# A change to a kernel

A Trainium2 kernel in raw Bass. Each change is traced through the code before it is run; then its result is given, and at the end why.

## The inputs

From the reference program:

~~~python
D_MODEL = 2048
BATCH = 1
SEQ = 512
DEPTH = 1
CHUNK = 64
Q_BLOCK = 128
SB_HEADS = 8
SB_HEAD_DIM = 128
SB_WIDTH = SB_HEADS * SB_HEAD_DIM
SA_HEADS = 8
SA_HEAD_DIM = 128
SA_WIDTH = SA_HEADS * SA_HEAD_DIM
IDX_HEADS = 16
IDX_DIM = 64
TOPK_MAX = 256
RMS_EPS = 1e-6
IN_WIDTH = 4 * SB_WIDTH + 4 * SA_WIDTH + IDX_HEADS * IDX_DIM + IDX_DIM + IDX_HEADS + 2 * D_MODEL
kernel_name = "hybrid_stickbreak_dsa_gated_block"
_drawn_inputs = setup_inputs
def setup_inputs(seed: int = 0) -> dict:
    key = jax.random.key(seed)
    ks = jax.random.split(key, 7)
    x = jax.random.normal(ks[0], (BATCH, SEQ, D_MODEL), jnp.float32)
    norm_gain = 1.0 + 0.01 * jax.random.normal(ks[1], (DEPTH, D_MODEL), jnp.float32)
    w_in = jax.random.normal(ks[2], (DEPTH, D_MODEL, IN_WIDTH), jnp.float32) * D_MODEL ** -0.5
    w_branch_sb = jax.random.normal(ks[3], (DEPTH, SB_WIDTH, D_MODEL), jnp.float32) * SB_WIDTH ** -0.5
    w_branch_sa = jax.random.normal(ks[4], (DEPTH, SA_WIDTH, D_MODEL), jnp.float32) * SA_WIDTH ** -0.5
    w_out = jax.random.normal(ks[5], (DEPTH, D_MODEL, D_MODEL), jnp.float32) * D_MODEL ** -0.5
    final_norm_gain = 1.0 + 0.01 * jax.random.normal(ks[6], (D_MODEL,), jnp.float32)
    return {"x": x, "norm_gain": norm_gain, "w_in": w_in, "w_branch_sb": w_branch_sb,
            "w_branch_sa": w_branch_sa, "w_out": w_out, "final_norm_gain": final_norm_gain}
def setup_inputs(seed=0):
    import zlib
    import numpy as np
    out = dict(_drawn_inputs(seed))
    spreads = {}
    factors = {'norm_gain': 3.462, 'final_norm_gain': 5.574}
    for name, (base, spread) in spreads.items():
        noise = np.random.default_rng([zlib.crc32(name.encode()), seed]).standard_normal(out[name].shape)
        drawn = base * np.exp(spread * noise) if base else spread * noise
        out[name] = __import__('jax').numpy.asarray(drawn.astype(out[name].dtype))
    for name, factor in factors.items():
        out[name] = (out[name] * factor).astype(out[name].dtype)
    return out
~~~

## The kernel

This version passes the check below. Parts that the changes do not touch are left out, as marked.

~~~python
from contextlib import ExitStack
import concourse.bass as bass
from concourse import mybir
D_MODEL, SEQ = 2048, 512
HEADS, HD = 8, 128
IDX_HEADS, IDX_DIM = 16, 64
TOPK = min(256, SEQ // 4)
EPS = 1e-6
P = 128
QT = SEQ // P
KT = D_MODEL // P
CW = 512
NS = KT // 2
RING = 4
# ... lines 15 to 22 left out
C_QIX, C_SB, C_SA, C_GATE, C_BRANCH, C_OUT, C_END = 0, 2, 10, 18, 26, 30, 34
C_LAST = C_END - 1
SHARED = 3
# ... lines 26 to 34 left out
def build(nc, x, norm_gain, w_in, w_branch_sb, w_branch_sa, w_out, final_gain, out):
    F, R, I = mybir.dt.float32, mybir.dt.float32r, mybir.dt.int32
# ... lines 37 to 46 left out
    TILE = 4 * SEQ
    region("u_hi", KT * TILE)
    region("u_lo", KT * TILE)
    region("area", 32 * TILE)
    region("stage", 2 * 2 * TILE)
    region("w_hi", RING * 2 * TILE)
    region("w_lo", RING * 2 * TILE)
# ... lines 54 to 59 left out
    u_hi = at("u_hi", [KT, SEQ], R, place["u_hi"])
    u_lo = at("u_lo", [KT, SEQ], R, place["u_lo"])
    hres = at("hres", [QT, D_MODEL], F, place["u_hi"])
    area = at("area", [32, SEQ], F, place["area"])
    area_r = at("area_r", [32, SEQ], R, place["area"])
    xs = at("xs", [QT, D_MODEL], F, place["area"])
    stage = at("stage", [2, 2, CW], F, place["stage"])
    w_hi = at("w_hi", [RING, 2, CW], R, place["w_hi"])
    w_lo = at("w_lo", [RING, 2, CW], R, place["w_lo"])
# ... lines 69 to 78 left out
    ixw = at("ixw", [KT, KW], F, work + 6 * TILE)
    ixw_hi = at("ixw_hi", [KT, KW], R, work + 6 * TILE + 4 * KT * KW)
    ixw_lo = at("ixw_lo", [KT, KW], R, work + 6 * TILE + 8 * KT * KW)
    junk = at("junk", [D_MODEL], F, place["u_lo"] + 12 * TILE)
    gain_rows = at("gain_rows", [P], F, place["late"])
    blank = at("blank", [CW], R, place["late"] + 4 * P)
    rstd_row = at("rstd_row", [SEQ], F, place["late"] + 4 * P + 4 * CW)
# ... lines 86 to 96 left out
    fgain = at("fgain", [D_MODEL], F, place["far"])
    junk2 = at("junk2", [2, CW], F, place["far"] + 4 * D_MODEL)
    assert place["far"] + 4 * D_MODEL + 8 * CW <= top[0]
    hg_last = at("hg_last", [QT, CW], F, work + 12 * TILE)
    last_hi = at("last_hi", [KT - 2 * SHARED, CW], R, place["u_lo"])
    last_lo = at("last_lo", [KT - 2 * SHARED, CW], R, work)
# ... lines 103 to 106 left out
    before = at("before", [P], F, place["const"] + 12 * P)
# ... lines 108 to 116 left out
    gain = small("gain", [KT])
    top8 = small("top8", [8])
    ss, var, root, rinv, tmp, rstd = [small(n, [QT]) for n in ("ss", "var", "root", "rinv", "tmp", "rstd")]
    nmax, psum_p, pinv = [small(n, [QT]) for n in ("nmax", "psum_p", "pinv")]
    slope = small("slope", [HEADS])
    ssq = small("ssq", [QT, 4])
    early = small("early", [QT])
    proj = [nc.alloc_psum_tensor(f"proj{i}", [P, CW], F) for i in range(4)]
    attn = [nc.alloc_psum_tensor(f"attn{i}", [P, CW], F) for i in range(4)]
    kw_bank = attn[3]
# ... lines 127 to 130 left out
    def turn_bank(k):
        return attn[k] if k < HEAD_START else attn[(k - HEAD_START) % TURN_BANKS]
# ... lines 133 to 136 left out
    def raw_u(k):
        return by_tile(area[:, 24 + k, :]) if k < KT // 2 else xs[:, :, P * k - D_MODEL // 2:P * k - D_MODEL // 2 + P]
# ... lines 139 to 146 left out
    out_rows = out[0].rearrange("(i p) d -> i p d", p=P)
    def sem(name):
        return nc.alloc_semaphore(name)
    strip_loaded = [sem("strip_loaded0"), sem("strip_loaded1")]
    strip_hi, strip_lo, strip_used = sem("strip_hi"), sem("strip_lo"), sem("strip_used")
    proj_done, proj_free = sem("proj_done"), sem("proj_free")
    x_loaded = [sem(f"x_loaded{p}") for p in range(NS)]
    gain_loaded, ixw_loaded, consts, masks = sem("gain_loaded"), sem("ixw_loaded"), sem("consts"), sem("masks")
    sumsq, norm_step, rooted = sem("sumsq"), sem("norm_step"), sem("rooted")
    cols_ready, cols_turned, row_ready = sem("cols_ready"), sem("cols_turned"), sem("row_ready")
    first_hi, first_lo = sem("first_hi"), sem("first_lo")
    raw_ready, raw_scaled, un_hi_ready, un_lo_ready = (
        sem("raw_ready"), sem("raw_scaled"), sem("un_hi_ready"), sem("un_lo_ready"))
    gain_turned, gain_ready, blank_ready = sem("gain_turned"), sem("gain_ready"), sem("blank_ready")
    xt_done, u_hi_ready, u_lo_ready = sem("xt_done"), sem("u_hi_ready"), sem("u_lo_ready")
    ixw_hi_ready, ixw_lo_ready, kw_done, kw_scaled = sem("ixw_hi_ready"), sem("ixw_lo_ready"), sem("kw_done"), sem("kw_scaled")
    kix_hi_ready, kix_lo_ready = sem("kix_hi_ready"), sem("kix_lo_ready")
    wix_turned, wix_step, wix_ready, dist_ready, far_ready = sem("wix_turned"), sem("wix_step"), sem("wix_ready"), sem("dist_ready"), sem("far_ready")
    qix_hi_ready = sem("qix_hi_ready")
    dots_done, relu_ready, relu_used, pick_step = sem("dots_done"), sem("relu_ready"), sem("relu_used"), sem("pick_step")
    og_free, qk_hi, qk_lo, v_hi, v_lo = sem("og_free"), sem("qk_hi"), sem("qk_lo"), sem("v_hi"), sem("v_lo")
    z_done, z_masked, e_step, e_ready, sp_ready = sem("z_done"), sem("z_masked"), sem("e_step"), sem("e_ready"), sem("sp_ready")
    hide_ready = sem("hide_ready")
    sp_summed, lw_ready, w_ready = sem("sp_summed"), sem("lw_ready"), sem("w_ready")
    w_low, av_done = sem("w_low"), sem("av_done")
    gate_exp, silu_step, o_ready, o_stored = sem("gate_exp"), sem("silu_step"), sem("o_ready"), sem("o_stored")
    lg_ready, max_ready, p_exp, inv_ready, p_ready = sem("lg_ready"), sem("max_ready"), sem("p_exp"), sem("inv_ready"), sem("p_ready")
    squares_turned, moved, pt_hi = sem("squares_turned"), sem("moved"), sem("pt_hi")
    sigmoid_ready = sem("sigmoid_ready")
    o_loaded = [sem(f"o_loaded{i}") for i in range(4)]
    o_first_hi, o_hi, o_lo = sem("o_first_hi"), sem("o_hi"), sem("o_lo")
    branch_sa_done, attn_free, mix_ready, mix_hi, mix_lo = (
        sem("branch_sa_done"), sem("attn_free"), sem("mix_ready"), sem("mix_hi"), sem("mix_lo"))
# ... lines 180 to 190 stand in the diff
        return o_first[:, t, :] if t < 4 else o_in[:, (t - 4) % 8, :]
    def bank_done(eng, c, e, strips=NS, done=proj_done, m=None):
        if e < 3:
            eng.wait_ge(done, (c if m is None else m) * 3 + (e + 1))
        else:
            eng.wait_ge(strip_used, c * NS + strips)
    SA_LOOPS = ((0, 4), (4, 6), (6, HEADS))
    V_LOOP = 4
    block = nc.Block()
    with block:
        @block.sync
        def _(sp):
            def load_x(p):
                sp.dma_start(xs[:, :, 2 * P * p:2 * P * p + 2 * P], x_cols[:, :, 2 * P * p:2 * P * p + 2 * P]
                             ).then_inc(x_loaded[p], 16)
            def load_strip(c, s, src):
                if not (isinstance(c, int) and NS * c + s < 2):
                    sp.wait_ge(strip_lo, c * NS + (s - 1))
                sp.dma_start(stage[:, s % 2, :, :], src).then_inc(strip_loaded[s % 2], 16)
            def load_chunk(c, source, col, moving=False):
                for s in range(NS):
                    load_strip(c, s, source(s)[:, :, ds(col, CW)] if not isinstance(col, int)
                               else source(s)[:, :, col:col + CW])
# ... lines 214 to 219 left out
            def first_strip(s):
                load_strip(C_QIX, s, rows(win)(s)[:, :, COL_QIX:COL_QIX + CW])
# ... lines 222 to 231 left out
            sp.dma_start(ixw[:, :, :], win[:, :, COL_KIX:COL_KIX + KW]).then_inc(ixw_loaded, 16)
            for s in range(4, NS):
                first_strip(s)
            load_chunk(C_QIX + 1, rows(win), COL_QIX + CW)
            def move_squares(c):
                sp.wait_ge(squares_turned, (c + (1 - C_SA)) * QT)
                for a in range(QT):
                    for b in range(QT):
                        sp.dma_start(x_in[SQ * b:SQ * b + SQ, a, :, :], turned[SQ * a:SQ * a + SQ, b, :, :]
                                     ).then_inc(moved, 16)
            with sp.Fori(C_SB, C_SA + 1) as c:
                load_chunk(c, rows(win), c * CW + (COL_SB - C_SB * CW))
            with sp.Fori(C_SA + 1, C_GATE) as c:
                load_chunk(c, rows(win), c * CW + (COL_SB - C_SB * CW), moving=True)
            with sp.Fori(C_GATE, C_BRANCH) as c:
                load_chunk(c, rows(win), c * CW + (COL_GATE - C_GATE * CW), moving=True)
            load_chunk(C_BRANCH, branch_rows, 0, moving=True)
            with sp.Fori(C_BRANCH + 1, C_OUT) as c:
                load_chunk(c, branch_rows, c * CW - C_BRANCH * CW)
# ... lines 251 to 260 stand in the diff
            g = nc.gpsimd
            g.memset(ident[:, :], 0.0).then_inc(consts, 1)
            g.memset(before[:, :], 1.0).then_inc(consts, 1)
            g.memset(neg_one[:, :], -1.0).then_inc(consts, 1)
            pool.wait_ge(consts, 3)
            g.affine_select(out=ident[:, :], in_=ident[:, :], compare_op=ALU.not_equal, fill=1.0,
                            base=0, pattern=[[-1, P]], channel_multiplier=1).then_inc(masks, 1)
            g.affine_select(out=before[:, :], in_=before[:, :], compare_op=ALU.is_gt, fill=0.0,
                            base=0, pattern=[[-1, P]], channel_multiplier=1).then_inc(masks, 1)
            pool.wait_ge(u_lo_ready, KT)
            for i in range(QT):
                g.iota(dist_i[:, OQ[i]:OQ[i] + WQ[i]], pattern=[[-1, WQ[i]]], base=P * i,
                       channel_multiplier=1).then_inc(dist_ready, 1)
            pool.nop(nofuse=True).then_inc(og_free, 1)
            def store_head(hh):
                pool.wait_ge(o_ready, hh + 1)
                pool.dma_start(o_dram[ds(hh, 1)].rearrange("a p s -> p (a s)"), og[:, :]).then_inc(o_stored, 16)
# ... lines 278 to 292 left out
            pool.wait_ge(strip_used, NS * C_OUT)
            pool.dma_start(hres[:, :, :], x[0].rearrange("(i p) d -> p i d", p=P)).then_inc(res_loaded, 16)
            pool.dma_start(fgain[:, :], final_gain.rearrange("(a d) -> a d", a=1).to_broadcast([P, D_MODEL])
                           ).then_inc(fgain_loaded, 16)
        @block.scalar
        def _(act):
            A = nc.scalar.activation
            def split_hi(c, s):
# ... lines 301 to 303 left out
                A(w_hi[:, s % RING, :, :], stage[:, s % 2, :, :], ACT.Copy).then_inc(strip_hi, 1)
# ... lines 305 to 311 left out
            def evacuate(c, dst):
                for e in range(4):
                    bank_done(act, c, e)
                    apart()
                    A(dst(e), proj[e][:, :], ACT.Copy).then_inc(proj_free, 1)
            def evacuate_rows(c, dst):
                for i in range(QT):
# ... lines 319 to 321 left out
                    A(d, proj[i][:, :].rearrange("p (h d) -> p h d", h=4), ACT.Copy).then_inc(proj_free, 1)
            def turned_high(k):
                if k < HEAD_START:
                    act.wait_ge(xt_done, k + 1)
                    A(u_hi[:, k, :], turn_bank(k)[:, :], ACT.Copy, scale=gain[:, k:k + 1]).then_inc(u_hi_ready, 1)
                else:
                    act.wait_ge(raw_ready, k + 1)
                    A(by_tile(u_hi[:, k, :]), raw_u(k), ACT.Copy).then_inc(u_hi_ready, 1)
# ... lines 330 to 332 left out
            def normal_high(p):
                for k in (2 * p, 2 * p + 1):
# ... lines 335 to 337 left out
                    A(by_tile(u_hi[:, k, :]), raw_u(k), ACT.Copy).then_inc(un_hi_ready, 1)
            def sum_of_squares(i, half):
                d = slice(D_MODEL // 2 * half, D_MODEL // 2 * half + D_MODEL // 2)
# ... lines 341 to 345 left out
                A(junk[:, 0:D_MODEL // 2], xs[:, i, d], ACT.Square,
                  accum_out=ssq[:, i, half:half + 1]).then_inc(sumsq, 1)
            act.dma_start(gain_rows[0:KT, :], norm_gain[0].rearrange("(t p) -> t p", p=P)).then_inc(gain_loaded, 16)
            nc.scalar.preload_act_table_set("sqrt_and_others")
            act.wait_ge(gain_turned, 1)
            A(gain[:, :], kw_bank[:, 0:KT], ACT.Copy).then_inc(gain_ready, 1)
# ... lines 352 to 354 left out
            A(w_hi[:, 0, 0, :], stage[:, 0, 0, :], ACT.Copy).then_inc(first_hi, 1)
            turned_high(1)
            A(w_hi[:, 0, 1, :], stage[:, 0, 1, :], ACT.Copy).then_inc(strip_hi, 1)
# ... lines 358 to 362 left out
            def in_first(s):
                def f():
# ... lines 365 to 369 left out
                    elif s == 3:
                        act.wait_ge(norm_step, 2)
                        A(root[:, :], var[:, :], ACT.Sqrt).then_inc(rooted, 1)
                        act.wait_ge(ixw_loaded, 16)
                        A(ixw_hi[:, :, :], ixw[:, :, :], ACT.Copy).then_inc(ixw_hi_ready, 1)
# ... lines 375 to 378 left out
            def in_second(s):
                def f():
                    if s < 6:
                        normal_high(s + 2)
                    if s == 5:
                        act.wait_ge(kw_scaled, 1)
                        for rows_ in HALVES:
                            A(kix_hi[rows_, :], kw_t[0:IDX_DIM, :], ACT.Copy).then_inc(kix_hi_ready, 1)
                    if s == 6:
                        act.wait_ge(dist_ready, QT)
                        A(far[:, :], dist_i[:, :], ACT.Abs).then_inc(far_ready, 1)
                        nc.scalar.preload_act_table_set("natural_log_exp_and_others")
                return f
            for c in range(C_QIX, C_SB):
                chunk(c, [(in_second if c else in_first)(s) for s in range(NS)])
                for e in range(4):
                    bank_done(act, c, e)
                    for par, rows_ in enumerate(HALVES):
                        A(area_r[rows_, 16 + 8 * c + 2 * e + par, :], proj[e][rows_, :],
                          ACT.Copy).then_inc(qix_hi_ready, 1)
            def relu_step(qi, s):
                def f():
                    for h in (2 * s, 2 * s + 1):
# ... lines 402 to 405 left out
                        A(relu[:, n % 2, 0:WQ[qi]], attn[h % 4][:, 0:WQ[qi]], ACT.Relu).then_inc(relu_ready, 1)
# ... lines 407 to 413 left out
            with act.Fori(C_SB + 4, C_SB + 6) as c:
                chunk(c)
                evacuate_rows(c, lambda cols: area[:, ds(c * 4 - 4 * C_SB, 4), cols])
# ... lines 417 to 419 left out
            def stage_qk(hh, q_slot, k_slot):
                def f():
                    act.wait_ge(strip_used, hh * NS + (NS * C_SA - NS + 3))
                    apart()
                    A(qh[:, :], area[:, ds(q_slot, 1), :], ACT.Copy, scale=SCALE).then_inc(qk_hi, 1)
                    A(kh[:, :], area[:, ds(k_slot, 1), :], ACT.Copy).then_inc(qk_hi, 1)
                return f
            def v_high(v_slot):
                A(vh[:, :], area[:, ds(v_slot, 1), :], ACT.Copy).then_inc(v_hi, 1)
            def gate_exp_z(hh, z_slot):
                act.wait_ge(og_free, hh + 1)
                apart()
                A(og[:, :], area[:, ds(z_slot, 1), :], ACT.Exp, scale=-1.0).then_inc(gate_exp, 1)
            def sb_steps(n):
                def e_tile(i):
                    t = eb[:, i, 0:WQ[i]]
                    act.wait_ge(z_masked, n * 4 + i + 1)
                    A(t, attn[i][:, 0:WQ[i]], ACT.Abs).then_inc(e_step, 1)
                    act.wait_ge(e_step, n * 8 + 2 * i + 1)
                    A(t, t, ACT.Exp, scale=-1.0).then_inc(e_step, 1)
                    act.wait_ge(e_step, n * 8 + 2 * i + 2)
                    A(t, t, ACT.Ln, bias=1.0).then_inc(e_ready, 1)
                def weights(i):
                    t = p_sa[:, i, 0:WQ[i]]
                    act.wait_ge(lw_ready, n * 4 + i + 1)
                    A(t, t, ACT.Exp).then_inc(w_ready, 1)
# ... lines 446 to 459 left out
            def turned_high(hh):
                act.wait_ge(moved, (hh + 1) * (16 * QT * QT))
                A(x_hi[:, :, :, :], x_in[:, :, :, :], ACT.Copy).then_inc(pt_hi, 1)
            for first, end in SA_LOOPS:
                with act.Fori(first, end) as n:
# ... lines 465 to 469 left out
                    if first == V_LOOP:
                        evacuate_rows(c, lambda cols: area[:, ds(n, 4, 8), cols])
                    else:
                        evacuate(c, lambda e: area[:, ds(n + 8 * e, 1), :])
            def sa_steps(n, slot):
                hh = n + HEADS
                def probs(i):
                    act.wait_ge(max_ready, n * 4 + i + 1)
                    t = p_sa[:, i, 0:WQ[i]]
                    A(t, t, ACT.Exp, bias=nmax[:, i:i + 1],
                      accum_out=psum_p[:, i:i + 1]).then_inc(p_exp, 1)
# ... lines 481 to 496 left out
            def o_high(ts):
                def f():
                    for t in ts:
                        if t % 4 == 0:
                            act.wait_ge(o_loaded[t // 4], 16)
                        if t == 4:
                            act.wait_ge(strip_used, NS * C_BRANCH)
                        A(u_hi[:, t, :], returned(t), ACT.Copy).then_inc(o_hi, 1)
                return f
            def sigmoid_steps(c):
                def f(e):
                    def g():
                        t = area[:, 8 * (c - C_BRANCH) + 2 * e:8 * (c - C_BRANCH) + 2 * e + 2, :] \
                            if isinstance(c, int) else area[:, ds(c * 8 + (2 * e - 8 * C_BRANCH), 2), :]
                        A(t, t, ACT.Sigmoid).then_inc(sigmoid_ready, 1)
                    return g
                return [f(e) for e in range(4)]
            def mix_high(c):
                for e in range(4):
                    d = c * 4 + (e - 4 * C_BRANCH)
                    act.wait_ge(mix_ready, d + 1)
                    apart()
                    A(area_r[:, ds(d * 2, 1), :], mix[:, e, :], ACT.Copy).then_inc(mix_hi, 1)
            sig = sigmoid_steps(C_BRANCH)
            chunk(C_BRANCH, [o_high(range(4, 8)), o_high(range(8, 12)), sig[0], o_high(range(12, 16)),
                             sig[1], sig[2], sig[3]])
            for e in range(4):
                act.wait_ge(mix_ready, e + 1)
                A(area_r[:, 2 * e, :], mix[:, e, :], ACT.Copy).then_inc(mix_hi, 1)
            with act.Fori(C_BRANCH + 1, C_OUT) as c:
                chunk(c, sigmoid_steps(c))
                mix_high(c)
            def squares(c, tiles=range(QT)):
                m = c - C_OUT
                for i in tiles:
                    act.wait_ge(h_ready, m * 4 + i + 1)
                    src = hres[:, i, CW * m:CW * m + CW] if isinstance(c, int) else hres[:, i, ds(m * CW, CW)]
                    acc = ssq[:, i, m:m + 1] if isinstance(c, int) else ssq[:, i, ds(m, 1)]
                    if 4 * m + i >= 2:
                        act.wait_ge(sq_done, m * 4 + i - 1)
                    A(junk2[:, i % 2, :], src, ACT.Square, accum_out=acc).then_inc(sq_done, 1)
            for c in range(C_OUT, C_LAST):
                chunk(c)
                if c == C_LAST - 1:
                    for s in range(LEAD, SHARED):
                        split_hi(C_LAST, s)
                squares(c)
            for s in range(SHARED, NS):
                t = 2 * (s - SHARED)
# ... lines 546 to 561 stand in the diff
        @block.vector
        def _(dve):
            V = nc.vector
            def split_lo(c, s):
                dve.wait_ge(strip_hi, c * NS + (s + 1))
                V.tensor_tensor(w_lo[:, s % RING, :, :], stage[:, s % 2, :, :],
                                w_hi[:, s % RING, :, :].bitcast(F), ALU.subtract).then_inc(strip_lo, 1)
            def chunk(c, steps=()):
                for s in range(NS):
                    split_lo(c, s + LEAD)
                    if s < len(steps) and steps[s]:
                        steps[s]()
            def rsqrt(cols, k, first, between=()):
                between = list(between)
                def step(ins):
                    ins.then_inc(norm_step, 1)
                    if between:
                        between.pop(0)()
                v_, r_, t_, y_, s_ = (t[:, cols] for t in (var, root, tmp, rinv, ss))
                step(V.tensor_scalar(v_, s_, 1.0 / D_MODEL, EPS, ALU.mult, ALU.add))
                dve.wait_ge(rooted, k)
                step(V.reciprocal(y_, r_))
                dve.wait_ge(norm_step, first + 2)
                step(V.tensor_tensor(t_, y_, y_, ALU.mult))
                dve.wait_ge(norm_step, first + 3)
                step(V.tensor_tensor(t_, t_, v_, ALU.mult))
                dve.wait_ge(norm_step, first + 4)
                step(V.tensor_scalar(t_, t_, -0.5, 1.5, ALU.mult, ALU.add))
                dve.wait_ge(norm_step, first + 5)
                step(V.tensor_tensor(rstd[:, cols], y_, t_, ALU.mult))
# ... lines 592 to 595 left out
            V.tensor_scalar(hide[:, :], before[:, :], -1.0, BIG, ALU.add, ALU.mult).then_inc(hide_ready, 1)
            def turned_raw(k):
                dve.wait_ge(xt_done, k + 1)
                if k == KT // 2:
                    dve.wait_ge(sumsq, QT)
                V.tensor_scalar(raw_u(k), by_tile(turn_bank(k)[:, :]), gain[:, k:k + 1], None,
                                ALU.mult).then_inc(raw_ready, 1)
            def turned_low(k):
                dve.wait_ge(u_hi_ready, k + 1)
                if k < HEAD_START:
                    V.scalar_tensor_tensor(u_lo[:, k, :], turn_bank(k)[:, :], gain[:, k:k + 1],
                                           u_hi[:, k, :].bitcast(F), ALU.mult, ALU.subtract).then_inc(u_lo_ready, 1)
# ... lines 608 to 611 left out
            def scale_raw(p):
                for k in (2 * p, 2 * p + 1):
                    dve.wait_ge(raw_ready, k + 1)
                    V.tensor_tensor(raw_u(k), raw_u(k), by_tile(rstd_row[:, :]), ALU.mult).then_inc(raw_scaled, 1)
# ... lines 616 to 623 left out
            V.tensor_tensor(w_lo[:, 0, 0, :], stage[:, 0, 0, :], w_hi[:, 0, 0, :].bitcast(F),
# ... lines 625 to 627 left out
            V.tensor_tensor(w_lo[:, 0, 1, :], stage[:, 0, 1, :], w_hi[:, 0, 1, :].bitcast(F),
# ... lines 629 to 636 left out
            def in_first(s):
                def f():
# ... lines 639 to 643 left out
                    if s == 3:
                        dve.wait_ge(sumsq, 2 * QT)
                        V.tensor_tensor(ss[:, :], ssq[:, :, 0], ssq[:, :, 1], ALU.add).then_inc(norm_step, 1)
# ... lines 647 to 649 left out
                        for i in range(QT):
                            V.tensor_scalar(rstd_cols[:, i, :], neg_one[:, :], rstd[:, i:i + 1], -1.0,
                                            ALU.mult, ALU.mult).then_inc(cols_ready, 1)
# ... lines 653 to 666 left out
            def index_keys_scaled():
                dve.wait_ge(kw_done, 1)
                V.tensor_tensor(kw_t[0:KW, :], kw_bank[0:KW, :], rstd_row[0:KW, :], ALU.mult).then_inc(kw_scaled, 1)
# ... lines 670 to 674 left out
            def index_weights():
                dve.wait_ge(wix_turned, 1)
                V.tensor_scalar(wix[:, :, :],
                                attn[0][:, 0:QT * KW].rearrange("p (i e) -> p i e", i=QT)[:, :, IDX_DIM:KW],
                                IDX_HEADS ** -0.5 * IDX_DIM ** -0.5, None, ALU.mult).then_inc(wix_step, 1)
                dve.wait_ge(wix_step, 1)
                for i in range(QT):
                    V.tensor_scalar(wix[:, i, 0:IDX_HEADS // 2], wix[:, i, 0:IDX_HEADS // 2], rstd[:, i:i + 1], None,
                                    ALU.mult).then_inc(wix_ready, 1)
# ... lines 684 to 698 left out
            for c in range(C_QIX, C_SB):
                chunk(c, [(in_second if c else in_first)(s) for s in range(NS)])
                for e in range(4):
                    dve.wait_ge(qix_hi_ready, 8 * c + 2 * e + 2)
                    for par, rows_ in enumerate(HALVES):
                        h = 16 + 8 * c + 2 * e + par
                        m = V.tensor_tensor(area_r[HALVES[1 - par], h, :], proj[e][rows_, :],
                                            area_r[rows_, h, :].bitcast(F), ALU.subtract)
                    m.then_inc(proj_free, 1)
            def score_step(qi, s):
                w = WQ[qi]
                acc = score[:, qi % 2, 0:w]
                for h in (2 * s, 2 * s + 1):
                    n = IDX_HEADS * (qi - 1) + h
                    dve.wait_ge(relu_ready, n + 1)
                    if h == 0:
                        if n == 0:
                            dve.wait_ge(wix_ready, QT)
                        V.tensor_scalar(acc, relu[:, n % 2, 0:w], wix[:, qi, h:h + 1], None,
                                        ALU.mult).then_inc(relu_used, 1)
                    else:
                        dve.wait_ge(relu_used, n)
                        V.scalar_tensor_tensor(acc, relu[:, n % 2, 0:w], wix[:, qi, h:h + 1], acc,
                                               ALU.mult, ALU.add).then_inc(relu_used, 1)
# ... lines 723 to 727 left out
            def pick_round(qi, r):
# ... lines 729 to 735 left out
                if r == ROUNDS - 1:
                    dve.wait_ge(pick_step, base + 2)
                    V.tensor_scalar(acc, acc, TAKEN, BIG, ALU.not_equal, ALU.mult).then_inc(pick_step, 1)
                    dve.wait_ge(pick_step, base + 3)
                    t = far[:, OQ[qi]:OQ[qi] + w]
                    V.tensor_tensor(t, t, acc, ALU.add).then_inc(far_ready, 1)
# ... lines 742 to 754 left out
            def qk_low(hh, q_slot, k_slot):
                def f():
                    dve.wait_ge(qk_hi, hh * 2 + 2)
                    V.scalar_tensor_tensor(ql[:, :], area[:, ds(q_slot, 1), :], SCALE, qh[:, :].bitcast(F),
                                           ALU.mult, ALU.subtract).then_inc(qk_lo, 1)
# ... lines 760 to 765 left out
            def silu(hh, z_slot):
                dve.wait_ge(gate_exp, hh + 1)
                V.tensor_scalar(og[:, :], og[:, :], 1.0, None, ALU.add).then_inc(silu_step, 1)
# ... lines 769 to 771 left out
                V.tensor_tensor(og[:, :], og[:, :], area[:, ds(z_slot, 1), :], ALU.mult).then_inc(silu_step, 1)
            def gated(hh):
                dve.wait_ge(av_done, hh + 1)
                dve.wait_ge(silu_step, hh * 3 + 3)
                V.tensor_tensor(og[:, :], attn[0][:, :], og[:, :], ALU.mult).then_inc(o_ready, 1)
            def sb_steps(n):
                def mask_z(i):
                    t = attn[i][:, P * i:P * i + P]
                    dve.wait_ge(z_done, n * 4 + i + 1)
                    V.tensor_tensor(t, t, hide[:, :], ALU.add).then_inc(z_masked, 1)
                def log_weights(i):
# ... lines 783 to 785 left out
                    V.scalar_tensor_tensor(t, attn[i][:, 0:w], 0.0, eb[:, i, 0:w],
                                           ALU.max, ALU.add).then_inc(sp_ready, 1)
                    dve.wait_ge(sp_ready, n * 4 + i + 1)
                    V.tensor_tensor_scan(t[:, ::-1], t[:, ::-1], t[:, ::-1], 0.0,
                                         ALU.add, ALU.max).then_inc(sp_summed, 1)
                    dve.wait_ge(sp_summed, n * 4 + i + 1)
                    V.tensor_tensor(t, attn[i][:, 0:w], t, ALU.subtract).then_inc(lw_ready, 1)
# ... lines 793 to 803 left out
            def turn_squares(hh, ready, first):
                dve.wait_ge(ready, first + QT)
# ... lines 806 to 816 left out
            def sa_steps(n, slot):
                hh = n + HEADS
                def logits(i):
# ... lines 820 to 822 left out
                    V.scalar_tensor_tensor(t, far[:, OQ[i]:OQ[i] + w], slope[:, ds(n, 1)], attn[i][:, 0:w],
                                           ALU.mult, ALU.add).then_inc(lg_ready, 1)
                    dve.wait_ge(lg_ready, n * 4 + i + 1)
                    V.tensor_reduce(nmax[:, i:i + 1], t, AX.X, ALU.max, negate=True).then_inc(max_ready, 1)
                def normalize(i):
# ... lines 828 to 831 left out
                    V.tensor_scalar(t, t, pinv[:, i:i + 1], None, ALU.mult).then_inc(p_ready, 1)
# ... lines 833 to 861 left out
            def slot_of(c, e, lo):
                if isinstance(c, int):
                    return slice(8 * (c - C_BRANCH) + 2 * e + lo, 8 * (c - C_BRANCH) + 2 * e + lo + 1)
                return ds(c * 8 + (2 * e + lo - 8 * C_BRANCH), 1)
            def mix_sb(c):
                m = c - C_BRANCH
                def f():
                    for e in range(4):
                        bank_done(dve, c, e, strips=NS // 2)
                        dve.wait_ge(sigmoid_ready, m * 4 + e + 1)
                        V.tensor_tensor(mix[:, e, :], proj[e][:, :], area[:, slot_of(c, e, 0), :],
                                        ALU.mult).then_inc(proj_free, 1)
                return f
            def mix_both(c):
                m = c - C_BRANCH
                for e in range(4):
# ... lines 878 to 880 left out
                    V.tensor_tensor(mix_sa[:, :], attn[e][:, :], area[:, slot_of(c, e, 1), :],
                                    ALU.mult).then_inc(attn_free, 1)
                    dve.wait_ge(attn_free, m * 4 + e + 1)
                    if e == 0:
                        dve.wait_ge(proj_free, c * 4 + 4)
                    V.tensor_tensor(mix[:, e, :], mix[:, e, :], mix_sa[:, :], ALU.add).then_inc(mix_ready, 1)
                for e in range(4):
                    dve.wait_ge(mix_hi, m * 4 + e + 1)
                    V.tensor_tensor(area_r[:, slot_of(c, e, 1), :], mix[:, e, :],
                                    area_r[:, slot_of(c, e, 0), :].bitcast(F), ALU.subtract).then_inc(mix_lo, 1)
            dve.wait_ge(o_loaded[0], 16)
            for t in range(4):
                if t % 2 == 0:
                    dve.wait_ge(strip_used, NS * (C_BRANCH - 1) + t // 2 + 1)
# ... lines 895 to 898 left out
            chunk(C_BRANCH, [o_low(range(4, 8)), o_low(range(8, 12)), None, o_low(range(12, 16)),
                             None, mix_sb(C_BRANCH)])
            mix_both(C_BRANCH)
            with dve.Fori(C_BRANCH + 1, C_OUT) as c:
                chunk(c, [None, None, None, None, None, mix_sb(c)])
                mix_both(c)
            def residual(c, tiles=range(QT), done=bank_done):
                m = c - C_OUT
                sl = slice(CW * m, CW * m + CW)
                for i in tiles:
                    t = hres[:, i, sl]
                    done(dve, c, i)
                    V.tensor_tensor(t, proj[i][:, :], t, ALU.add).then_inc(h_ready, 1)
                for i in tiles:
                    t = hres[:, i, sl]
                    dve.wait_ge(sq_done, m * 4 + i + 1)
                    V.tensor_tensor(t, t, fgain[:, sl], ALU.mult).then_inc(hg_ready, 1)
            for c in range(C_OUT, C_LAST):
                chunk(c)
                if c == C_LAST - 1:
                    for s in range(LEAD, SHARED):
                        split_lo(C_LAST, s)
# ... lines 921 to 927 stand in the diff
                V.tensor_tensor(last_lo[:, t:t + 2, :], stage[:, s % 2, :, :],
                                last_hi[:, t:t + 2, :].bitcast(F), ALU.subtract).then_inc(strip_lo, 1)
            m = C_LAST - C_OUT
            dve.wait_ge(sq_done, 4 * m)
            for i in range(QT):
                V.tensor_reduce(ss[:, i:i + 1], ssq[:, i, 0:m], AX.X, ALU.add).then_inc(early_step, 1)
# ... lines 934 to 944 stand in the diff
                V.scalar_tensor_tensor(v_, ssq[:, i, m:m + 1], 1.0 / D_MODEL, early[:, i:i + 1],
# ... lines 946 to 962 stand in the diff
                nc.tensor.matmul(out_, a_hi, b_hi, start=start, stop=False, skip_group_check=free)
# ... lines 964 to 970 stand in the diff
                for e in range(4):
                    for j in range(2):
                        t = 2 * s + j
                        st, en = first and j == 0, last and j == 1
                        if st and free_of is not None:
                            free_of(e)
                        cols = slice(P * e, P * e + P)
                        r = s % RING
                        if tokens == "u":
                            m = mm3(banks[e][:, :], u_hi[:, t, cols], u_lo[:, t, cols],
# ... lines 981 to 987 stand in the diff
                        if en and e < 3:
                            m.then_inc(done, 1)
                m.then_inc(strip_used, 1)
            def chunk(c, steps=(), tokens=None, ready=None):
                def bank_free(e):
                    if tokens == "mixed" and not isinstance(c, int):
                        pe.wait_ge(h_ready, c * 4 + (e - 3 - 4 * C_OUT))
                    elif not (isinstance(c, int) and c == 0):
                        pe.wait_ge(proj_free, c * 4 + (e - 3))
                for s in range(NS):
                    strip(c, s, s == 0, s == NS - 1, tokens, free_of=bank_free, ready=ready)
                    if s < len(steps) and steps[s]:
                        steps[s]()
            def turn_x(k):
                if k % 2 == 0:
                    pe.wait_ge(x_loaded[k // 2], 16)
                if k >= HEAD_START:
# ... lines 1005 to 1008 left out
            def index_keys(ts):
                for t in ts:
                    m = mm3(kw_bank[0:KW, :], ixw_hi[:, t, :], ixw_lo[:, t, :], u_hi[:, t, :], u_lo[:, t, :],
                            t == 0, t == KT - 1)
                if ts[-1] == KT - 1:
                    m.then_inc(kw_done, 1)
            def keep_busy(n):
                for _ in range(n):
                    nc.tensor.matmul(proj[3][:, :], blank[:, 0:P], blank[:, :], start=True, stop=True)
# ... lines 1018 to 1021 left out
            nc.tensor.transpose(kw_bank[:, 0:KT], gain_rows[0:KT, :], ident[0:KT, 0:KT]).then_inc(gain_turned, 1)
# ... lines 1023 to 1026 left out
            def first_strip():
                for j in range(2):
# ... lines 1029 to 1035 left out
                    for e in range(4):
                        cols = slice(P * e, P * e + P)
                        m = mm3(proj[e][:, :], w_hi[:, 0, j, cols], w_lo[:, 0, j, cols],
# ... lines 1039 to 1056 left out
            for s in range(1, NS):
                strip(C_QIX, s, False, s == NS - 1, ready=lambda t: pe.wait_ge(u_lo_ready, t + 1))
                between_strips(s)
            def turn_wix():
                pe.wait_ge(kw_scaled, 1)
                pe.wait_ge(raw_ready, KT)
                for i in range(QT):
                    m = nc.tensor.transpose(attn[0][:, KW * i:KW * i + KW], kw_t[0:KW, P * i:P * i + P],
                                            ident[0:KW, 0:KW])
                m.then_inc(wix_turned, 1)
            chunk(C_QIX + 1, [None] * 6 + [turn_wix], ready=lambda t: pe.wait_ge(un_lo_ready, t + 1))
            def dots(qi, s):
                def f():
                    for h in (2 * s, 2 * s + 1):
# ... lines 1071 to 1077 left out
                        q = area_r[:, 16 + h, P * qi:P * qi + P]
                        o_ = attn[h % 4][:, 0:WQ[qi]]
# ... lines 1080 to 1085 left out
            with pe.Fori(C_SB + 4, C_SB + 6) as c:
                chunk(c, tokens="u")
            with pe.Fori(C_SB + 6, C_SA) as c:
                chunk(c)
            def times_v(hh):
                pe.wait_ge(v_lo, hh + 1)
                pe.wait_ge(w_low, hh + 1)
                for i in range(QT):
                    b = slice(BK[i], BK[i] + QT - i)
                    v = slice(P * i, P * i + P)
                    m = mm3(attn[0][:, P * i:SEQ], vh[:, v], vl[:, v],
# ... lines 1097 to 1099 left out
            def scores(hh):
                pe.wait_ge(qk_lo, hh * 2 + 2)
                for i in range(QT):
                    q = slice(P * i, P * i + P)
                    mm3(attn[i][:, 0:WQ[i]], qh[:, q], ql[:, q], kh[:, 0:WQ[i]], kl[:, 0:WQ[i]],
# ... lines 1105 to 1107 left out
            for first, end in SA_LOOPS:
                with pe.Fori(first, end) as n:
                    chunk(n + C_SA, head_steps(n), tokens="u" if first == V_LOOP else None)
# ... lines 1111 to 1114 left out
            def branch_chunk(c):
                m_ = c - C_BRANCH
                def sb_free(e):
                    pe.wait_ge(proj_free, c * 4 + (e - 3))
                def sa_free(e):
                    if isinstance(c, int):
                        pe.wait_ge(o_ready, 2 * HEADS)
                    else:
                        pe.wait_ge(attn_free, m_ * 4 + (e - 3))
                ready = (lambda t: pe.wait_ge(o_lo, t + 1)) if isinstance(c, int) else None
                for s in range(NS):
                    h = NS // 2
                    if s < h:
                        strip(c, s, s == 0, s == h - 1, free_of=sb_free, ready=ready)
                    else:
                        strip(c, s, s == h, s == NS - 1, banks=attn, free_of=sa_free, done=branch_sa_done,
                              ready=ready)
            branch_chunk(C_BRANCH)
            with pe.Fori(C_BRANCH + 1, C_OUT) as c:
                branch_chunk(c)
# ... lines 1135 to 1150 stand in the diff
    import numpy as np
    import concourse.bacc as bacc
    from concourse.bass_utils import run_bass_kernel_spmd
    nc = bacc.Bacc("TRN2", target_bir_lowering=False, num_devices=1,
                   dynamic_dma_scratch_size=8192)
    arrays, args = {}, []
    for name in _INS:
        a = np.ascontiguousarray(inputs[name])
        arrays[f"in_{name}"] = a
        args.append(nc.dram_tensor(f"in_{name}", a.shape, mybir.dt.from_np(a.dtype), kind="ExternalInput").ap())
    args.append(nc.dram_tensor("out_h", (1, SEQ, D_MODEL), mybir.dt.float32, kind="ExternalOutput").ap())
    build(nc, *args)
    r = run_bass_kernel_spmd(nc, [arrays], core_ids=[0])
    return r.results[0]["out_h"]
~~~

## The check

Each version is built for the chip and then run in the instruction-level simulator with its race detector on. The run must end, and the outputs must be finite and agree with the reference within bounds. A version can fail by a data race, a semaphore race, a deadlock, NaN or inf, wrong values, a read of memory that it has not written, or a refusal by the build. The simulator fills memory that was never written with NaN and refuses most reads of bytes that still belong to an earlier tile.

## Change 1, to the kernel above

~~~diff
--- before.py
+++ after.py
@@ -180,11 +180,12 @@
     res_loaded, fgain_loaded, h_ready, sq_done, y_stored = (
         sem("res_loaded"), sem("fgain_loaded"), sem("h_ready"), sem("sq_done"), sem("y_stored"))
     y_ready = [sem(f"y_ready{i}") for i in range(4)]
-    Y_CUTS = (0, 768, 1280, 1536, D_MODEL)
+    Y_CUTS = (0, 640, 1088, 1536, D_MODEL)
     def y_part(i, part):
         return hg_last[:, i, :] if part == 3 else hres[:, i, Y_CUTS[part]:Y_CUTS[part + 1]]
     early_step, fin_step = sem("early_step"), sem("fin_step")
     hg_ready, last_done = sem("hg_ready"), sem("last_done")
+    laid, gain_halved = sem("laid"), sem("gain_halved")
     SCALE = float(HD) ** -0.5
     HALVES = (slice(0, IDX_DIM), slice(IDX_DIM, P))
     def returned(t):
@@ -251,10 +252,10 @@
             with sp.Fori(C_OUT, C_END) as c:
                 load_chunk(c, rows(wout), c * CW - C_OUT * CW)
             for i in range(QT):
-                for part in (0, 1):
+                for part in (0, 3):
                     cols = slice(Y_CUTS[part], Y_CUTS[part + 1])
                     sp.wait_ge(y_ready[part], i + 1)
-                    sp.dma_start(out_rows[i][:, cols], hres[:, i, cols]).then_inc(y_stored, 16)
+                    sp.dma_start(out_rows[i][:, cols], y_part(i, part)).then_inc(y_stored, 16)
             sp.wait_ge(y_stored, 16 * 4 * QT)
         @block.gpsimd
         def _(pool):
@@ -546,16 +547,18 @@
                 act.wait_ge(strip_loaded[s % 2], 16 * (C_LAST * NS // 2 + s // 2 + 1))
                 A(last_hi[:, t:t + 2, :], stage[:, s % 2, :, :], ACT.Copy).then_inc(strip_hi, 1)
             nc.scalar.preload_act_table_set("sqrt_and_others")
+            m = C_LAST - C_OUT
             for i in range(QT):
-                squares(C_LAST, (i,))
-                act.wait_ge(fin_step, 5 * i + 1)
+                act.wait_ge(last_done, i + 1)
+                act.wait_ge(sq_done, m * 4 + i - 1)
+                A(junk2[:, i % 2, :], attn[i][:, :], ACT.Square, accum_out=ssq[:, i, m:m + 1]).then_inc(sq_done, 1)
+                act.wait_ge(fin_step, 4 * i + 1)
                 A(root[:, i:i + 1], var[:, i:i + 1], ACT.Sqrt).then_inc(rooted, 1)
-                act.wait_ge(fin_step, 5 * i + 5)
-                act.wait_ge(hg_ready, 4 * (C_LAST - C_OUT) + i + 1)
-                for part in (2, 3):
+                act.wait_ge(fin_step, 4 * i + 4)
+                for part in (1, 2):
                     t = y_part(i, part)
                     A(t, t, ACT.Copy, scale=rstd[:, i:i + 1]).then_inc(y_ready[part], 1)
-                for part in (2, 3):
+                for part in (1, 2):
                     cols = slice(Y_CUTS[part], Y_CUTS[part + 1])
                     act.wait_ge(y_ready[part], i + 1)
                     act.dma_start(out_rows[i][:, cols], y_part(i, part)).then_inc(y_stored, 16)
@@ -921,7 +924,13 @@
                 if c == C_OUT:
                     dve.wait_ge(res_loaded, 16)
                     dve.wait_ge(fgain_loaded, 16)
+                    V.tensor_scalar(fgain[:, :], fgain[:, :], -0.5, None, ALU.mult).then_inc(gain_halved, 1)
+                    dve.wait_ge(gain_halved, 1)
                 residual(c)
+                if c == C_OUT:
+                    dve.wait_ge(attn_free, 4 * (C_OUT - C_BRANCH))
+                    for i in range(QT):
+                        V.tensor_copy(attn[i][:, :], hres[:, i, D_MODEL - CW:D_MODEL]).then_inc(laid, 1)
             for s in range(SHARED, NS):
                 t = 2 * (s - SHARED)
                 dve.wait_ge(strip_hi, NS * C_LAST + s + 1)
@@ -934,11 +943,6 @@
             dve.wait_ge(early_step, QT)
             V.tensor_scalar(early[:, :], ss[:, :], 1.0 / D_MODEL, EPS, ALU.mult, ALU.add).then_inc(early_step, 1)
             for i in range(QT):
-                t = hres[:, i, CW * m:D_MODEL]
-                dve.wait_ge(last_done, i + 1)
-                V.tensor_tensor(t, proj[i][:, :], t, ALU.add).then_inc(h_ready, 1)
-                dve.wait_ge(h_ready, 4 * m + i + 1)
-                V.tensor_tensor(hg_last[:, i, :], t, fgain[:, CW * m:D_MODEL], ALU.mult).then_inc(hg_ready, 1)
                 v_, r_, t_, y_ = (a[:, i:i + 1] for a in (var, root, tmp, rinv))
                 dve.wait_ge(early_step, QT + 1)
                 dve.wait_ge(sq_done, 4 * m + i + 1)
@@ -946,17 +950,15 @@
                                        ALU.mult, ALU.add).then_inc(fin_step, 1)
                 dve.wait_ge(rooted, i + 2)
                 V.reciprocal(y_, r_).then_inc(fin_step, 1)
-                dve.wait_ge(fin_step, 5 * i + 2)
+                dve.wait_ge(fin_step, 4 * i + 2)
                 V.tensor_scalar(t_, v_, y_, y_, ALU.mult, ALU.mult).then_inc(fin_step, 1)
-                dve.wait_ge(fin_step, 5 * i + 3)
-                V.tensor_scalar(t_, t_, -0.5, 1.5, ALU.mult, ALU.add).then_inc(fin_step, 1)
-                dve.wait_ge(fin_step, 5 * i + 4)
-                V.tensor_tensor(rstd[:, i:i + 1], y_, t_, ALU.mult).then_inc(fin_step, 1)
-                dve.wait_ge(fin_step, 5 * i + 5)
-                dve.wait_ge(hg_ready, 4 * m + i + 1)
-                for part in (0, 1):
-                    t = hres[:, i, Y_CUTS[part]:Y_CUTS[part + 1]]
-                    V.tensor_scalar(t, t, rstd[:, i:i + 1], None, ALU.mult).then_inc(y_ready[part], 1)
+                dve.wait_ge(fin_step, 4 * i + 3)
+                V.scalar_tensor_tensor(rstd[:, i:i + 1], t_, -3.0, y_, ALU.add, ALU.mult).then_inc(fin_step, 1)
+                dve.wait_ge(fin_step, 4 * i + 4)
+                t = hres[:, i, Y_CUTS[0]:Y_CUTS[1]]
+                V.tensor_scalar(t, t, rstd[:, i:i + 1], None, ALU.mult).then_inc(y_ready[0], 1)
+                V.scalar_tensor_tensor(hg_last[:, i, :], attn[i][:, :], rstd[:, i:i + 1], fgain[:, CW * m:D_MODEL],
+                                       ALU.mult, ALU.mult).then_inc(y_ready[3], 1)
         @block.tensor
         def _(pe):
             def mm3(out_, a_hi, a_lo, b_hi, b_lo, start, stop, free=False):
@@ -964,7 +966,7 @@
                 nc.tensor.matmul(out_, a_hi, b_lo, start=False, stop=False, skip_group_check=free)
                 return nc.tensor.matmul(out_, a_lo, b_hi, start=False, stop=stop, skip_group_check=free)
             def strip(c, s, first, last, tokens=None, banks=proj, free_of=None, done=proj_done,
-                      ready=None):
+                      ready=None, laid_before=False):
                 pe.wait_ge(strip_lo, c * NS + (s + 1))
                 if ready:
                     ready(2 * s + 1)
@@ -981,7 +983,7 @@
                                     w_hi[:, r, j, :], w_lo[:, r, j, :], st, en)
                         elif tokens == "mixed":
                             m = mm3(banks[e][:, :], area_r[:, 2 * t, cols], area_r[:, 2 * t + 1, cols],
-                                    w_hi[:, r, j, :], w_lo[:, r, j, :], st, en)
+                                    w_hi[:, r, j, :], w_lo[:, r, j, :], st, en, laid_before)
                         else:
                             m = mm3(banks[e][:, :], w_hi[:, r, j, cols], w_lo[:, r, j, cols],
                                     u_hi[:, t, :], u_lo[:, t, :], st, en)
@@ -1135,16 +1137,16 @@
             chunk(C_OUT, tokens="mixed", ready=lambda t: pe.wait_ge(mix_lo, t + 1))
             with pe.Fori(C_OUT + 1, C_LAST) as c:
                 chunk(c, tokens="mixed")
+            pe.wait_ge(laid, QT)
             for s in range(SHARED):
-                strip(C_LAST, s, s == 0, False, tokens="mixed",
-                      free_of=lambda e: pe.wait_ge(h_ready, 4 * (C_LAST - 1 - C_OUT) + e + 1))
+                strip(C_LAST, s, False, False, tokens="mixed", banks=attn, laid_before=True)
             for i in range(QT):
                 for t in range(2 * SHARED, KT):
                     if i == 0 and t % 2 == 0:
                         pe.wait_ge(strip_lo, NS * C_LAST + t // 2 + 1)
                     cols = slice(P * i, P * i + P)
-                    m = mm3(proj[i][:, :], area_r[:, 2 * t, cols], area_r[:, 2 * t + 1, cols],
-                            last_hi[:, t - 2 * SHARED, :], last_lo[:, t - 2 * SHARED, :], False, t == KT - 1)
+                    m = mm3(attn[i][:, :], area_r[:, 2 * t, cols], area_r[:, 2 * t + 1, cols],
+                            last_hi[:, t - 2 * SHARED, :], last_lo[:, t - 2 * SHARED, :], False, t == KT - 1, True)
                 m.then_inc(last_done, 1)
 _INS = ["x", "norm_gain", "w_in", "w_branch_sb", "w_branch_sa", "w_out", "final_norm_gain"]
 def kernel(**inputs):
~~~

### Trace

1. Hunks in order.
 - `Y_CUTS` becomes 0, 640, 1088, 1536, 2048; new semaphores `laid` and `gain_halved`.
 - SP stores parts 0 and 3 through `y_part`.
 - ACT's tail squares `attn[i]` directly, counts `fin_step` by 4, and scales and stores parts 1 and 2.
 - DVE at `C_OUT` multiplies `fgain` by -0.5 and, after `residual`, copies `hres[:, i, 1536:2048]` into `attn[i]`.
 - DVE's tail drops the last residual add and the last `hg_ready` group, forms `rstd` in four steps, and writes part 0 and `hg_last`.
 - `strip` gains `laid_before`, passed as the group-check skip.
 - PE waits `laid` and accumulates chunk `C_LAST` in `attn` with no start flag.

2. Cuts and names. Part 0 is 0:640, part 1 is 640:1088, part 2 is 1088:1536, and part 3 is `hg_last`, stored to 1536:2048, which is 512 columns and matches CW. All 2048 columns are stored once. DVE increments `y_ready[0]` and `y_ready[3]`, ACT increments `y_ready[1]` and `y_ready[2]`, each once per i. SP waits for 0 and 3, ACT for 1 and 2. Sixteen DMAs add 16 each, so `y_stored` reaches 256 = 16 * 4 * QT. The final wait wants the full total, so two queues sharing it is harmless.

3. Is `attn` free when DVE copies into it? `attn_free` rises by four in each `mix_both`, and chunks 26 to 29 give 16. The wait is `4 * (C_OUT - C_BRANCH)` = 16. It follows the last DVE read of `attn[3]`. That read consumes the finished bank; the exact bank wait stands in omitted lines 878 to 880, which the passing version also needs for its value. In chunks 30 to 32 PE writes `proj` only, and chunk 33 waits for `laid` before it writes `attn`, so no PE write meets the copies. ACT has no `attn` access in the printed lines there.

4. Is the copied data right? `hres` arrives by DMA under `res_loaded` 16, which DVE waits for at `C_OUT`. `residual(C_OUT)` alters columns 0:512 only, and the later ones 512:1024 and 1024:1536. Columns 1536:2048 therefore still hold x. The copy writes fp32 into PSUM from VectorE, which is a legal dtype and engine.

5. Does a matmul without start add to the laid data? The Trainium skill's PSUM page says VectorE writes leave `has_written` alone, and that a matmul without the first flag adds where the bit is set and overwrites where it is clear. The last TensorE writes to each `attn[e]` are in branch chunk 29: `strip(c, s, s == h, ..., banks=attn)`. The first, with start, clears the bank's bits and sets all 512 columns on 128 partitions; the others keep them set. Each `attn[e]` is `[P, CW]` fp32, a whole bank, so no other tensor's start clears it. The stop flag does not clear bits. The nonzero seed is kept on every element.

6. Start flags in the new chunk. `strip(C_LAST, s, False, False, ..., banks=attn, laid_before=True)` makes `st` False at s = 0, 1, 2, and `mm3` sends the skip to all three matmuls. The later loop passes `False, t == KT - 1, True`. Tiles 0 to 5 come from the strips and 6 to 15 from the loop; each is used once. With `free_of` absent, is any bank wait lost? `pe.wait_ge(laid, QT)` stands before the first strip and QT copies give 4, so every bank is laid. `proj` is no longer written, so its reads by `residual` are safe.

7. Can `laid` deadlock? DVE reaches the copies after `residual(C_OUT)`, which needs PE's chunk 30 and ACT's `squares(C_OUT)`. PE waits for `laid` only after chunks 30 to 32. DVE needs nothing of chunk 33 to reach the copies. The wait is met.

8. ACT tail. m = 3. For i = 0 the waits are `last_done` 1 and `sq_done` 11; twelve squares have been issued before. For i = 1 it is 12, for i = 3 it is 14, met by its own square of i = 1, which covers the `junk2` slot. `last_done` is incremented by the last matmul of bank i. PE then writes `attn[i+1]`, a different bank. Old `h_ready` waits for m = 3 disappear together with their increments: no remaining wait needs a value above 12.

9. DVE tail counts. Per i, `fin_step` rises at var, reciprocal, t and `rstd`. For i = 0: ACT waits 1 before the root, `rooted` reaches 2 counting the earlier norm root, DVE waits `i + 2` = 2, then 2, 3, 4. For i = 3: 13, then 14, 15, 16. Every addend comes from DVE in that order. ACT's wait at 4i + 4 is met by the `rstd` write.

10. The removed `hg_ready` waits raise the main question: what orders the m = 2 gain multiplies of `hres` before ACT scales parts 1 and 2, and before DVE scales part 0? ACT waits `fin_step` 4i + 4, raised by a much later DVE instruction. VectorE is strict FIFO by the Trainium skill's TensorE page. The kernel already rests on a later increment covering earlier DVE work: in the index query chunk two subtracts read `proj[e]`, only the second carries `m.then_inc(proj_free, 1)`, and PE overwrites both halves on it. For DVE itself, the wait on `fin_step` 4i + 4 concerns an instruction many places after the multiply, with several intervening completions waited for (`early_step`, `fin_step`). Both reads are ordered after the multiply.

11. Other same-engine reads. The `fgain` scaling in place is followed by `dve.wait_ge(gain_halved, 1)` before `residual` reads it, and `fgain_loaded` precedes it. `rstd` is read by DVE after the wait for its own increment. `attn[i]` is read by DVE after `sq_done` 12 + i + 1, which ACT gives after `last_done`; ACT may then square `attn[i+1]`, another bank.

12. Values. y = 1/root, t = v*y*y, stored `rstd` = (t - 3)*y, which is -2 times y*(1.5 - 0.5t). With gain -0.5g the product is the correct positive scale. Parts 0 to 2 were multiplied by the halved gain in `residual` for m = 0, 1, 2, all after the scaling. Part 3 multiplies by `fgain[:, 1536:2048]` directly. Sums of squares use h without gain: `squares` waits `h_ready`, the multiply in `residual` waits `sq_done`, and `attn[i]` holds x plus projection. No later use takes the old `rstd`.

13. Operands and space. `scalar_tensor_tensor` into `hg_last` has one PSUM tensor, one SBUF tensor and a [P, 1] scalar, which is legal. `last_lo` takes 10 TILE from `work`; `hg_last` starts at 12 TILE, so they are apart, and its first write still follows `last_done`. Part 0 and parts 1, 2 are disjoint columns.

14. Weighing: no fault was found. The riskiest new access is the accumulation onto VectorE-written `attn[i]`; it is closed by `pe.wait_ge(laid, QT)` and the bits left set by the branch strips. Next is the lost `hg_ready` wait, closed by `act.wait_ge(fin_step, 4 * i + 4)`. The forecast is a pass.

Verdict before the run: it passes the check (chance of passing: 87 in 100).

### Result

The version passed the check. It also gave the right result on a Trainium2 chip.

## Why change 1 passed

A near version failed with a data race:

~~~text
PsumBankConflict: PSUM bank conflict (core 0): Activation READ(attn0) and the earlier DVE READ(attn0) both use PSUM bank 4, partitions 0-31, and nothing orders them: the earlier instruction is DVE instruction #1105 and engine Activation is only synchronized with DVE instructions through #1099.
Prior Instruction I-3958 : DVE TensorTensor wait:S[last_done]>=1 out=[dt.float32@hg_last_91_set:[[2048, 128], [1, 512]]] in=[dt.float32@attn0_set:[[512, 128], [1, 512]], dt.float32@fgain_89_set+1536:[[2048, 128], [1, 512]]] op=AluOpType.mult  update:S[hg_ready]++1
[cut]
~~~

From that version to this one (the hunks that bear on the fault; 3 others are left out):

~~~diff
--- before.py
+++ after.py
@@ -945,7 +944,4 @@
             V.tensor_scalar(early[:, :], ss[:, :], 1.0 / D_MODEL, EPS, ALU.mult, ALU.add).then_inc(early_step, 1)
             for i in range(QT):
-                dve.wait_ge(last_done, i + 1)
-                V.tensor_tensor(hg_last[:, i, :], attn[i][:, :], fgain[:, CW * m:D_MODEL], ALU.mult
-                                ).then_inc(hg_ready, 1)
                 v_, r_, t_, y_ = (a[:, i:i + 1] for a in (var, root, tmp, rinv))
                 dve.wait_ge(early_step, QT + 1)
@@ -960,8 +956,8 @@
                 V.scalar_tensor_tensor(rstd[:, i:i + 1], t_, -3.0, y_, ALU.add, ALU.mult).then_inc(fin_step, 1)
                 dve.wait_ge(fin_step, 4 * i + 4)
-                dve.wait_ge(hg_ready, 4 * m + i + 1)
-                for part in (0, 1):
-                    t = hres[:, i, Y_CUTS[part]:Y_CUTS[part + 1]]
-                    V.tensor_scalar(t, t, rstd[:, i:i + 1], None, ALU.mult).then_inc(y_ready[part], 1)
+                t = hres[:, i, Y_CUTS[0]:Y_CUTS[1]]
+                V.tensor_scalar(t, t, rstd[:, i:i + 1], None, ALU.mult).then_inc(y_ready[0], 1)
+                V.scalar_tensor_tensor(hg_last[:, i, :], attn[i][:, :], rstd[:, i:i + 1], fgain[:, CW * m:D_MODEL],
+                                       ALU.mult, ALU.mult).then_inc(y_ready[3], 1)
         @block.tensor
         def _(pe):
~~~

The easiest place to break was bank `attn[i]`, which two engines now read after `last_done`. ACT squares it: `A(junk2[:, i % 2, :], attn[i][:, :], ACT.Square, ...)`. DVE multiplies it into `hg_last`. The near version issued the DVE multiply on `last_done` alone, as ACT did its square. The message names that pair: Activation READ(attn0) against DVE READ(attn0), bank 4, with Activation synchronized only through #1099 while the read was #1105. The message and the PSUM page agree that two engines reading one bank and quadrant unordered is a conflict.

The passing version drops that multiply, and in the tail DVE reads `attn[i]` only in the final `V.scalar_tensor_tensor(hg_last[:, i, :], attn[i][:, :], rstd[:, i:i + 1], ...)`. Before it stands `dve.wait_ge(sq_done, 4 * m + i + 1)`, met by ACT's square of the same bank, and the `fin_step` chain that produces `rstd`. ACT's next PSUM read is `attn[i + 1]`, another bank.

The laid sum holds too. The PSUM page says VectorE writes leave the written bits alone, and the branch strips' matmuls left them set, so unstarted matmuls add. `pe.wait_ge(laid, QT)` orders the copies before them. The chip run gave the right result.

The trace in hindsight. The forecast was right. Step 11 decided the bank question: `sq_done` 12 + i + 1 precedes DVE's read, and ACT moves to another bank. Steps 5 and 6 decided the accumulation. One loose claim is false: step 10 asks what orders "the m = 2 gain multiplies" before "DVE scales part 0"; part 0 is columns 0:640, touched by m = 0 and m = 1 only, so m = 2 (1024:1536) does not reach it. Its answer still holds. Step 14 ranked accumulation as riskiest and did not rank the two-engine read of `attn[i]`, the place the near version broke. Step 3 rested on left-out lines for the exact bank wait. The result settles the doubts about the seed in PSUM and the skipped group check.

To carry over. When a final residual sum moves into PSUM and two engines then read that bank, check that one engine's read waits for a completion of the other's read, since the matmul's semaphore alone leaves the two reads unordered.
